# A change to a kernel

A Trainium2 kernel in Tile for eight cores. Each change is traced through the code before it is run; then its result is given, and at the end why.

## The inputs

From the reference program:

~~~python
D_MODEL = 2048
BATCH = 1
SEQ = 256
DEPTH = 1
MIX_WIDTH = D_MODEL
ATTN_WIDTH = MIX_WIDTH // 2
N_ATTN_HEADS = 8
HEAD_DIM = ATTN_WIDTH // N_ATTN_HEADS
ROT_DIM = HEAD_DIM // 4
ROPE_THETA = 500000.0
MOBA_BLOCK = 256
MOBA_TOPK = 3
Q_CHUNK = 32
REC_WIDTH = MIX_WIDTH - ATTN_WIDTH
N_REC_BLOCKS = 16
REC_BLOCK_DIM = REC_WIDTH // N_REC_BLOCKS
CONV_WIDTH = 4
RGLRU_C = 8.0
IN_COLS = 3 * ATTN_WIDTH + 2 * REC_WIDTH
D_FF = ((8 * D_MODEL // 3 + 127) // 128) * 128
FFN_HALF = 0.5
EPS = 1e-6
kernel_name = "macaron_moba_rglru_hybrid_layer"
_drawn_inputs = setup_float32
def setup_float32(seed: int = 0) -> dict:
    key = jax.random.key(0)
    ks = jax.random.split(key, 32)
    f32 = jnp.float32
    L = DEPTH
    def nrm(k, shape, scale):
        return jax.random.normal(k, shape, f32) * scale
    def gain(k, n):
        return 1.0 + 0.05 * jax.random.normal(k, (L, n), f32)
    a0 = jax.random.uniform(ks[13], (L, REC_WIDTH), f32, 0.9, 0.999)
    return {
        "x": nrm(ks[0], (BATCH, SEQ, D_MODEL), 1.0),
        "ffn1_pre_g": gain(ks[1], D_MODEL),
        "ffn1_w_gate_up": nrm(ks[2], (L, D_MODEL, 2 * D_FF), D_MODEL ** -0.5),
        "ffn1_w_down": nrm(ks[3], (L, D_FF, D_MODEL), D_FF ** -0.5),
        "ffn1_post_g": gain(ks[4], D_MODEL),
        "mix_pre_g": gain(ks[5], D_MODEL),
        "w_in": nrm(ks[6], (L, D_MODEL, IN_COLS), D_MODEL ** -0.5),
        "conv_w": nrm(ks[7], (L, CONV_WIDTH, REC_WIDTH), CONV_WIDTH ** -0.5),
        "conv_b": nrm(ks[8], (L, REC_WIDTH), 0.01),
        "rg_w_a": nrm(ks[9], (L, N_REC_BLOCKS, REC_BLOCK_DIM, REC_BLOCK_DIM), REC_BLOCK_DIM ** -0.5),
        "rg_b_a": nrm(ks[10], (L, REC_WIDTH), 0.01),
        "rg_w_x": nrm(ks[11], (L, N_REC_BLOCKS, REC_BLOCK_DIM, REC_BLOCK_DIM), REC_BLOCK_DIM ** -0.5),
        "rg_b_x": nrm(ks[12], (L, REC_WIDTH), 0.01),
        "rg_lambda": jnp.log(a0) - jnp.log1p(-a0),
        "attn_out_g": gain(ks[14], ATTN_WIDTH),
        "rec_out_g": gain(ks[15], REC_WIDTH),
        "w_out": nrm(ks[16], (L, MIX_WIDTH, D_MODEL), MIX_WIDTH ** -0.5),
        "mix_post_g": gain(ks[17], D_MODEL),
        "ffn2_pre_g": gain(ks[18], D_MODEL),
        "ffn2_w_gate_up": nrm(ks[19], (L, D_MODEL, 2 * D_FF), D_MODEL ** -0.5),
        "ffn2_w_down": nrm(ks[20], (L, D_FF, D_MODEL), D_FF ** -0.5),
        "ffn2_post_g": gain(ks[21], D_MODEL),
    }
def setup_float32(seed=0):
    import zlib
    import numpy as np
    out = dict(_drawn_inputs(seed))
    spreads = {}
    factors = {'conv_b': 3.109, 'rg_b_a': 42.243, 'rg_b_x': 26.089, 'ffn2_post_g': 3.493}
    for name, (base, spread) in spreads.items():
        noise = np.random.default_rng([zlib.crc32(name.encode()), seed]).standard_normal(out[name].shape)
        drawn = base * np.exp(spread * noise) if base else spread * noise
        out[name] = __import__('jax').numpy.asarray(drawn.astype(out[name].dtype))
    for name, factor in factors.items():
        out[name] = (out[name] * factor).astype(out[name].dtype)
    return out
def setup_inputs():
    return {k: jnp.asarray(v).astype(jnp.bfloat16) for k, v in setup_float32(0).items()}
~~~

## The kernel

This version passes the check below.

~~~python
import numpy as np
import ml_dtypes
from contextlib import ExitStack
import concourse.bass as bass
from concourse import mybir
C8 = ("core_a", "core_b", "hbm")
BF = mybir.dt.bfloat16
F32 = mybir.dt.float32
I32 = mybir.dt.int32
ACT = mybir.ActivationFunctionType
ALU = mybir.AluOpType
AX = mybir.AxisListType
ENG = mybir.EngineType
EPS = 1e-6
GROUPS = [list(range(8))]
def input_shard_spec():
    return {
        "ffn1_w_down": (None, C8, None),
        "ffn2_w_down": (None, C8, None),
        "w_out": (None, None, C8),
        "conv_w": (None, None, C8),
        "conv_b": (None, C8),
        "rg_w_a": (None, C8, None, None),
        "rg_b_a": (None, C8),
        "rg_w_x": (None, C8, None, None),
        "rg_b_x": (None, C8),
        "rg_lambda": (None, C8),
        "attn_out_g": (None, C8),
        "rec_out_g": (None, C8),
    }
def _consts():
    cb = np.zeros((128, 576), np.float32)
    cb[:, 0:128] = 1.0 / 2048
    q = np.arange(128)
    cb[:, 128:256] = np.where(q[None, :] > q[:, None], -1e30, 0.0)
    for m in range(16):
        cb[m + 16, 256 + m] = -1.0
        cb[m, 256 + 16 + m] = 1.0
    for p in range(128):
        cb[p, 288 + p % 16] = 1.0
        cb[p, 304 + 8 * (p % 16) + 7] = 1.0
    for c in range(8):
        cb[c, 440 + c:568:8] = 1.0
    cb[:, 570] = 1.0 / 1024
    cs = np.zeros((32, 512), np.float32)
    inv = 500000.0 ** (-np.arange(0, 32, 2, dtype=np.float32) / np.float32(32))
    ang = np.arange(256, dtype=np.float32)[None, :] * inv.astype(np.float32)[:, None]
    cs[:, 0:256] = np.concatenate([np.cos(ang), np.cos(ang)], 0)
    cs[:, 256:512] = np.concatenate([np.sin(ang), np.sin(ang)], 0)
    t = np.arange(128) // 8
    ct = ((t[:, None] == t[None, :]) / 2048.0).astype(np.float32)
    return cb.astype(ml_dtypes.bfloat16), cs, ct
def kernel(tc, ins, outs):
    nc = tc.nc
    V, S, T, G, Y = nc.vector, nc.scalar, nc.tensor, nc.gpsimd, nc.sync
    pid = nc.sync.partition_id()
    cb_np, cs_np, ct_np = _consts()
    cb_d = nc.inline_tensor(cb_np, name="cbf16")
    cs_d = nc.inline_tensor(cs_np, name="cossin")
    ct_d = nc.inline_tensor(ct_np, name="ctok")
    with ExitStack() as es:
        es.enter_context(tc.manual_schedule(engines={ENG.PE, ENG.Activation, ENG.DVE, ENG.Pool}))
        wp = es.enter_context(tc.sbuf_pool(name="wts", bufs=1))
        cp = es.enter_context(tc.sbuf_pool(name="cst", bufs=1))
        ap = es.enter_context(tc.sbuf_pool(name="act", bufs=1))
        sp = es.enter_context(tc.sbuf_pool(name="scr", bufs=2))
        pp = es.enter_context(tc.psum_pool(name="ps", bufs=1))
        ep = tc.alloc_tile_pool(name="early", bufs=1)
        def bank(tag, dt=F32):
            return pp.tile([128, 512 if dt == F32 else 1024], dt, tag=tag, bufs=3, name="bk" + tag)
        def sbank(dt=F32):
            return pp.tile([128, 512 if dt == F32 else 1024], dt, tag="s", bufs=2, name="sbk")
        dmas = []
        def wload(out, in_, depth=3):
            d = Y.dma_start(out, in_)
            if len(dmas) >= depth:
                tc.add_manual_dep(
                    d.ins, dmas[-depth].ins.name,
                    mybir.DependencyInfo(mybir.DependencyClass.Sync, mybir.DependencyReason.DATA),
                    reason="few loads in flight",
                )
            dmas.append(d)
            return d
        def lnexp_tables():
            S.add_instruction(mybir.InstLoadActFuncSet(name=nc.get_next_instruction_name(), ins=[], outs=[], act_func_set_id=6))
        vec = lambda n: ins[n].rearrange("o (k p) -> (o k) p", p=128)
        lnexp_tables()
        ident = cp.tile([128, 128], BF, name="ident")
        G.memset(ident[:], 0.0)
        G.affine_select(ident[:], ident[:], pattern=[[-1, 128]], compare_op=ALU.not_equal, fill=1.0, base=0, channel_multiplier=1)
        warm = ep.tile([128, 512], BF, name="warm")
        V.memset(warm[:], 0.0)
        epst = cp.tile([128, 1], F32, name="epst")
        V.memset(epst[:], EPS)
        dumt = cp.tile([128, 1], F32, name="dumt")
        onef = cp.tile([128, 128], F32, name="onef")
        V.memset(onef[:], 1.0)
        def touch(f):
            S.activation(dumt[:], epst[:], f)
        xt = [ep.tile([128, 2048], BF, tag="xt", bufs=2, name="xt") for h in range(2)]
        x0 = ins["x"][0]
        vg = cp.tile([16, 128], BF, name="vg1")
        Y.dma_start(xt[0][:, 0:1024], x0[0:128, 0:1024])
        Y.dma_start(vg[:], vec("ffn1_pre_g"))
        Y.dma_start(xt[0][:, 1024:2048], x0[0:128, 1024:2048])
        GU = {1: [], 2: []}
        def load_gu(n, k):
            W = ins[f"ffn{n}_w_gate_up"][0].rearrange("(k p) (t c) -> p k t c", p=128, t=2)
            w = wp.tile([128, 2, 688], BF, tag="wgu", bufs=16, name="wgu")
            wload(w[:], W[:, k, :, bass.ds(pid * 688, 688)])
            GU[n].append(w)
        wd = [wp.tile([128, 5, 512], BF, name=f"wd{c}") for c in range(4)]
        wdt = wp.tile([48, 2048], BF, name="wdt")
        def load_d(n):
            W = ins[f"ffn{n}_w_down"][0]
            wload(wdt[:], W[640:688, :])
            for c in range(4):
                for j0, j1 in ((0, 3), (3, 5)):
                    wload(wd[c][:, j0:j1], W[128 * j0:128 * j1, 512 * c:512 * c + 512].rearrange("(j p) f -> p j f", p=128))
        load_gu(1, 0)
        load_gu(1, 1)
        wload(xt[1][:], x0[128:256, :])
        for k in range(2, 16):
            load_gu(1, k)
        load_d(1)
        win = [wp.tile([128, 16, 128], BF, name=f"win{s}") for s in range(5)]
        WI = ins["w_in"][0].rearrange("(k p) (s c) -> p k s c", p=128, s=5)
        xo = cp.tile([32, 2048], BF, name="xo")
        for i, s in enumerate((3, 0, 1, 4, 2)):
            for b in range(4):
                wload(win[s][:, 4 * b:4 * b + 4], WI[:, 4 * b:4 * b + 4, s, bass.ds(pid * 128, 128)], 4)
            if i == 0:
                for h in range(2):
                    wload(xo[16 * h:16 * h + 16, :], x0[bass.ds(pid * 16 + 128 * h, 16), :], 4)
        wout = wp.tile([128, 16, 256], BF, name="wout")
        WO = ins["w_out"][0].rearrange("(k p) c -> p k c", p=128)
        for b in range(4):
            wload(wout[:, 4 * b:4 * b + 4], WO[:, 4 * b:4 * b + 4])
        cb = cp.tile([128, 576], BF, name="cb")
        cs = cp.tile([32, 512], F32, name="cs")
        ct = cp.tile([128, 128], F32, name="ct")
        par = cp.tile([128, 128], BF, name="par")
        G.memset(par[:], 0.0)
        wab = cp.tile([128, 2, 128], BF, name="wab")
        G.memset(wab[:], 0.0)
        for i, n in enumerate(["ffn1_post_g", "mix_pre_g", "mix_post_g", "ffn2_pre_g"]):
            G.dma_start(par[16 * i:16 * i + 16, :], vec(n))
        G.dma_start(par[80:84, :], ins["conv_w"][0])
        for i, n in enumerate(["conv_b", "rg_b_a", "rg_b_x", "rg_lambda", "attn_out_g", "rec_out_g"]):
            G.dma_start(par[84 + i:85 + i, :], ins[n][:, :])
        G.dma_start(cb[:], cb_d[:, :])
        for i, n in enumerate(["rg_w_a", "rg_w_x"]):
            for b in range(2):
                G.dma_start(wab[64 * b:64 * b + 64, i, 64 * b:64 * b + 64], ins[n][0, b])
        G.dma_start(cs[:], cs_d[:, :])
        G.dma_start(ct[:], ct_d[:, :])
        gf8 = cp.tile([8, 256], BF, name="gf8")
        G.dma_start(gf8[:], ins["ffn2_post_g"].rearrange("o (c f) -> (o c) f", c=8))
        ones = cb[:, 0:128]
        mask = cb[:, 128:256]
        rotm = cb[0:32, 256:288]
        sel = cb[:, 288:304]
        spread = lambda c: cb[:, 311 - c:439 - c]
        rep8 = cb[0:8, 440:568]
        onec = cb[:, 570:571]
        def two(shape, dt, name):
            return [ap.tile(shape, dt, name=f"{name}{h}") for h in range(2)]
        recv = [[ap.tile([128, 512], BF, name=f"rv{h}{c}") for c in range(4)] for h in range(2)]
        hAB = [ap.tile([128, 8, 16, 16], BF, name=f"hAB{h}") for h in range(2)]
        mg = two([128, 8, 258], BF, "mg")
        yr = two([128, 256], BF, "yr")
        fin = [hAB[h][:].rearrange("p r k a -> p r (k a)") for h in range(2)]
        shared = [t[:] for hh in recv for t in hh]
        shared += [t[:] for l in (mg, yr, hAB) for t in l]
        cc = es.enter_context(tc.collective(replica_groups=GROUPS, shared_outs=shared, sems=32))
        nsem = [0]
        def xfer(out, in_, **kw):
            s = cc.sems[nsem[0]]
            nsem[0] += 1
            inc = cc.remote_dma_broadcast_einops(out, in_, remote_sem=s, **kw)
            cc.wait_inc(s, inc, acquire=[out])
        A2A = "R (S a) f -> S (R a) f"
        def newton(v, shape, pool, tag, iters=2):
            y = pool.tile(shape, F32, tag=tag + "y", name="rsy")
            t = pool.tile(shape, F32, tag=tag + "t", name="rst")
            V.tensor_scalar(y.bitcast(I32)[:], v.bitcast(I32)[:], -0.5, 1597463007.0, ALU.mult, ALU.add)
            for _ in range(iters):
                V.tensor_tensor(t[:], y[:], y[:], ALU.mult)
                V.scalar_tensor_tensor(t[:], t[:], -0.5, v[:], ALU.mult, ALU.mult)
                V.scalar_tensor_tensor(y[:], t[:], 1.5, y[:], ALU.add, ALU.mult)
            return y
        def act_rsqrt(src, shape, tag, scale=1.0):
            l = sp.tile(shape, F32, tag=tag, name="lnt")
            S.activation(l[:], src, ACT.Ln, scale=scale, bias=epst[:])
            S.activation(l[:], l[:], ACT.Exp, scale=-0.5)
            return l
        wps = bank("g")
        for _ in range(7):
            T.matmul(wps[:], warm[:, 0:128], warm[:], start=True, stop=True)
        hT = [ep.tile([128, 16, 128], BF, name=f"hT1_{h}") for h in range(2)]
        g1 = cp.tile([128, 16], F32, name="g1")
        def x_in(h, q):
            tp = sbank(BF)
            for k in range(4):
                kk = 4 * q + k
                T.transpose(tp[:, 128 * k:128 * k + 128], xt[h][:, 128 * kk:128 * kk + 128], ident[:])
            V.tensor_tensor(
                hT[h][:, 4 * q:4 * q + 4, :], tp[:, 0:512].rearrange("p (k t) -> p k t", k=4),
                g1[:, 4 * q:4 * q + 4].unsqueeze(2).broadcast_to([128, 4, 128]), ALU.mult)
        vps = sbank(BF)
        T.transpose(vps[:, 0:16], vg[:], ident[0:16, 0:16])
        V.tensor_copy(g1[:], vps[:, 0:16])
        for q in range(4):
            x_in(0, q)
        def gu_mm(w, hsrc, k, banks):
            st, en = k == 0, k == 15
            b0, b1, b2 = banks
            plan = []
            for t in range(2):
                for j in range(4):
                    o = 256 * t + 128 * (j % 2)
                    plan.append(((b0, b1)[j // 2][:, o:o + 128], w[:, t, 128 * j:128 * j + 128], t == 0 and j % 2 == 0))
            plan.append((b2[:, 0:128], w[:, 0, 512:640], True))
            plan.append((b2[:, 128:256], w[:, 1, 512:640], False))
            mm = [(0.067, lambda o=o, lw=lw, f=f: T.matmul(o, lw, hsrc, start=st and f, stop=en, skip_group_check=True))
                  for o, lw, f in plan]
            mm += [(0.04, lambda t=t: T.matmul(b2[64 * t:64 * t + 48, 256:384], w[:, t, 640:688], hsrc, start=False, stop=en,
                                               skip_group_check=True, tile_position=(0, 64 * t))) for t in range(2)]
            return mm
        def ffn_evict(h, banks, rbc):
            b0, b1, b2 = banks
            hid = ap.tile([128, 6, 128], BF, tag=f"hid{h}", name="hid")
            def glu(g, u, out, parts, cols, mid=None):
                if rbc is not None:
                    gs = sp.tile([128, 256], F32, tag="gs", bufs=3, name="gs")
                    gs = gs[0:parts, 0:cols]
                    if cols == 256:
                        V.tensor_tensor(gs.rearrange("p (j t) -> p j t", j=2), g.rearrange("p (j t) -> p j t", j=2),
                                        rbc[0:parts].unsqueeze(1).broadcast_to([parts, 2, 128]), ALU.mult)
                    else:
                        V.tensor_tensor(gs, g, rbc[0:parts], ALU.mult)
                    g = gs
                if mid is None:
                    th = sp.tile([128, 256], F32, tag="th", bufs=3, name="th")
                    mid = th[0:parts, 0:cols]
                S.activation(mid, g, ACT.Silu)
                yield
                V.tensor_tensor(out, mid, u, ALU.mult)
                yield
            th2 = sp.tile([128, 128], F32, tag="th2", bufs=1, name="th2")
            gl = [glu(bk[:, 0:256], bk[:, 256:512], hid[:, 2 * bi:2 * bi + 2, :].rearrange("p j t -> p (j t)"), 128, 256)
                  for bi, bk in ((0, b0), (1, b1))]
            gl.append(glu(b2[:, 0:128], b2[:, 128:256], hid[:, 4, :], 128, 128))
            gl.append(glu(b2[0:48, 256:384], b2[64:112, 256:384], hid[0:48, 5, :], 48, 128, th2[64:112, :]))
            next(gl[0])
            for i in range(4):
                if i < 3:
                    next(gl[i + 1])
                next(gl[i])
            return hid
        def down_items(h, hid, c, scale):
            st = {}
            sc = scale if scale is not None else 1.0
            def mm(j):
                if j == 0:
                    st["bk"] = bank("g")
                if j < 5:
                    T.matmul(st["bk"][:], hid()[:, j, :], wd[c][:, j, :], start=j == 0, stop=False)
                else:
                    T.matmul(st["bk"][:], hid()[0:48, 5, :], wdt[:, 512 * c:512 * c + 512], start=False, stop=True)
            def evict():
                part = sp.tile([128, 512], BF, tag="part", bufs=4, name="part")
                V.tensor_scalar(part[:, 0:256], st["bk"][:, 0:256], sc, None, ALU.mult)
                S.activation(part[:, 256:512], st["bk"][:, 256:512], ACT.Copy, scale=sc)
                xfer(recv[h][c][:], part[:], rearrange=A2A)
            return [(0.263, lambda j=j: mm(j)) for j in range(6)] + [(0, evict)]
        def run(items):
            for _, f in items:
                f()
        queue = []
        def fill(us):
            while queue and us > 0:
                c, f = queue.pop(0)
                f()
                us -= c
        bck = lambda t: t[:].unsqueeze(1).broadcast_to([128, 16, 16])
        bca = lambda col: col.unsqueeze(2).broadcast_to([128, 16, 16])
        def stats(sq):
            ps = sbank()
            for k in range(16):
                T.matmul(ps[:, 0:16], ones, sq[:, 16 * k:16 * k + 16], start=k == 0, stop=k == 15)
            return act_rsqrt(ps[:, 0:16], [128, 16], "lnn")
        def norm_chain(fps, fview, gview, oview, gpre, xres, xnew, hout):
            sq = sp.tile([128, 256], BF, tag="sq", name="sq")
            S.activation(sq[:], fps, ACT.Square)
            fg = sp.tile([128, 16, 16], F32, tag="fg", name="fg")
            V.tensor_tensor(oview(fg), fview, gview, ALU.mult)
            yield
            r = stats(sq)
            V.tensor_tensor(fg[:], fg[:], bck(r), ALU.mult)
            V.tensor_tensor(xnew[:], fg[:], xres[:], ALU.add)
            sq2 = sp.tile([128, 256], BF, tag="sq", name="sq")
            S.activation(sq2[:], xnew[:].rearrange("p k a -> p (k a)"), ACT.Square)
            hg = sp.tile([128, 16, 16], F32, tag="hg", bufs=1, name="hg")
            V.tensor_tensor(hg[:], xnew[:], bca(gpre), ALU.mult)
            yield
            r2 = stats(sq2)
            hm = sp.tile([128, 16, 16], BF, tag="hm", name="hm")
            V.tensor_tensor(hm[:], hg[:], bck(r2), ALU.mult)
            xfer(hout[:], hm[:], repeat="R p k a -> S p R k a")
            yield
        def ffn1_norm(h):
            ps = sbank()
            for k in range(16):
                T.matmul(ps[:, 16 * k:16 * k + 16], recv[h][k // 4][:, 128 * (k % 4):128 * (k % 4) + 128], sel,
                         start=True, stop=True)
            yield from norm_chain(ps[:, 0:256], ps[:, 0:256].rearrange("p (k a) -> p k a", k=16), bca(gpost1[:]),
                                  lambda t: t[:], gmixpre, xres_[h], x1[h], hAB[h])
        def mix_norm(h):
            jr = lambda v: v.rearrange("p (r j) a -> p j r a", j=2)
            ps = sbank()
            for j in range(2):
                T.matmul(ps[:, 128 * j:128 * j + 128], yr[h][:, 128 * j:128 * j + 128], ident[:], start=True, stop=True)
            yield from norm_chain(ps[:, 0:256], ps[:, 0:256].rearrange("p (j r a) -> p j r a", j=2, r=8), jr(bca(gmixpost)),
                                  lambda t: jr(t[:]), g2pre, x1[h], x2[h], hAB[h])
        rtok, rbc = [], []
        def x_stats(h):
            ssq = sp.tile([128, 2], F32, tag="ssq", name="ssq")
            junk = sp.tile([128, 1024], BF, tag="junk", bufs=1, name="junk")
            for i in range(2):
                S.activation(junk[:], xt[h][:, 1024 * i:1024 * i + 1024], ACT.Square, accum_out=ssq[:, i:i + 1])
            l = sp.tile([128, 1], F32, tag="ssl", name="ssl")
            S.activation(l[:], ssq[:, 0:1], ACT.Identity, bias=ssq[:, 1:2])
            r = cp.tile([128, 1], F32, name=f"rtok{h}")
            S.activation(r[:], l[:], ACT.Ln, scale=1.0 / 2048, bias=epst[:])
            S.activation(r[:], r[:], ACT.Exp, scale=-0.5)
            dg = sp.tile([128, 128], F32, tag="dg", name="dg")
            S.activation(dg[:], ident[:], ACT.Copy, scale=r[:])
            rtok.append(r)
            yield
            ps = sbank()
            T.matmul(ps[:, 0:128], onef[:], dg[:], start=True, stop=True)
            rb = cp.tile([128, 128], F32, name=f"rbc{h}")
            V.tensor_copy(rb[:], ps[:, 0:128])
            rbc.append(rb)
            yield
        prm = cp.tile([128, 128], F32, name="prm")
        gpost1 = cp.tile([128, 16], F32, name="gpost1")
        spm = cp.tile([128, 4], F32, name="spm")
        m4 = cp.tile([128, 1], F32, name="m4")
        bh = cp.tile([128, 2], F32, name="bh")
        cdg = cp.tile([128, 4, 128], BF, name="cdg")
        gfin = cp.tile([128, 256], F32, name="gfin")
        xres_ = [cp.tile([128, 16, 16], F32, name=f"xres{h}") for h in range(2)]
        gmixpre, gmixpost, g2pre = prm[:, 16:32], prm[:, 32:48], prm[:, 48:64]
        cbias, gat, grc = prm[:, 84:85], prm[:, 88:89], prm[:, 89:90]
        def params():
            pps = sbank(BF)
            T.transpose(pps[:, 0:128], par[:], ident[:])
            V.tensor_copy(prm[:], pps[:, 0:128])
            lam = prm[:, 87:88]
            V.tensor_scalar(spm[:, 0:1], lam, -1.0, None, ALU.mult)
            V.tensor_tensor(spm[:, 1:2], spm[:, 0:1], lam, ALU.min)
            S.activation(spm[:, 1:2], spm[:, 1:2], ACT.Exp)
            S.activation(spm[:, 2:3], spm[:, 1:2], ACT.Ln, bias=1.0)
            touch(ACT.Silu)
            V.tensor_scalar(spm[:, 0:1], spm[:, 0:1], 0.0, None, ALU.max)
            V.tensor_scalar(gpost1[:], prm[:, 0:16], 0.5, None, ALU.mult)
            V.tensor_scalar(bh[:], prm[:, 85:87], 0.5, None, ALU.mult)
            for j in range(4):
                V.tensor_scalar(cdg[:, j, :], ident[:], prm[:, 80 + j:81 + j], None, ALU.mult)
            V.tensor_tensor(spm[:, 0:1], spm[:, 0:1], spm[:, 2:3], ALU.add)
            V.tensor_scalar(m4[:], spm[:, 0:1], -4.0, None, ALU.mult)
        gub = [[bank(t) for _ in range(3)] for t in "gb"]
        hid = [None, None]
        xs0 = x_stats(0)
        next(xs0)
        for k in range(16):
            run(gu_mm(GU[1][k], hT[0][:, k, :], k, gub[0]))
            if 2 <= k < 6:
                x_in(1, k - 2)
            if k == 6:
                xs1 = x_stats(1)
                next(xs1)
                next(xs0)
            if k == 10:
                next(xs1)
            if k == 13:
                params()
            queue += gu_mm(GU[1][k], hT[1][:, k, :], k, gub[1])
            if 4 <= k < 15:
                fill(0.3)
        hid[0] = ffn_evict(0, gub[0], rbc[0][:])
        def glu1():
            hid[1] = ffn_evict(1, gub[1], rbc[1][:])
            touch(ACT.Tanh)
        lnexp_tables()
        fill(2.0)
        for c in range(4):
            run(down_items(0, lambda: hid[0], c, rtok[0][:]))
            if c < 3:
                fill(0.4)
        queue.append((0, glu1))
        for c in range(4):
            queue += down_items(1, lambda: hid[1], c, rtok[1][:])
        x1 = [cp.tile([128, 16, 16], F32, name=f"x1_{h}") for h in range(2)]
        x2 = [cp.tile([128, 16, 16], F32, name=f"x2_{h}") for h in range(2)]
        def own_x():
            xps = sbank(BF)
            for k in range(16):
                T.transpose(xps[:, 32 * k:32 * k + 32], xo[:, 128 * k:128 * k + 128], ident[0:32, 0:32])
            for h in range(2):
                V.tensor_copy(xres_[h][:], xps[:, 0:512].rearrange("p (k a) -> p k a", k=16)[:, :, 16 * h:16 * h + 16])
        own_x()
        n0 = ffn1_norm(0)
        fill(2.2)
        next(n0)
        fill(0.45)
        next(n0)
        fill(1.3)
        next(n0)
        fill(2.5)
        while hid[1] is None:
            fill(0.01)
        for k in range(16):
            load_gu(2, k)
        n1 = ffn1_norm(1)
        xf = {}
        xz = ap.tile([128, 16, 136], BF, name="xz")
        def own_tok(h):
            if h == 0:
                G.memset(xz[:], 0.0)
                gps = sbank()
                T.matmul(gps[:, 0:256], rep8, gf8[:], start=True, stop=True)
                V.tensor_scalar(gfin[:], gps[:, 0:256], 0.5, None, ALU.mult)
            G.tensor_copy(xz[:].rearrange("p k (a c) -> p k a c", c=8)[:, :, 0:16, 7], x2[h][:])
            ps = sbank()
            for kk in range(2):
                for c in range(8):
                    T.matmul(ps[:, 128 * kk:128 * kk + 128], xz[:, 2 * c + kk, 7 - c:135 - c], ident[:],
                             start=c == 0, stop=c == 7)
            xf[h] = cp.tile([128, 256], F32, name=f"xf{h}")
            S.copy(xf[h][:], ps[:, 0:256])
        ep.release()
        mp = es.enter_context(tc.sbuf_pool(name="mix", bufs=2, reuse_waits="tile"))
        xrb = mp.tile([128, 260], BF, bufs=1, name="xrb")
        V.memset(xrb[:, 0:3], 0.0)
        hrec = mp.tile([128, 256], F32, bufs=1, name="hrec")
        qk, vt = [], []
        v3 = lambda o: o.rearrange("p (r a) -> p r a", r=8)
        def proj(h, s, out):
            for k in range(16):
                T.matmul(v3(out), win[s][:, k, :], hAB[h][:, :, k, :], start=k == 0, stop=k == 15)
        def mixer(h):
            t0 = 128 * h
            nk = 128 * (h + 1)
            sc = 128.0 ** -0.5
            msg = ap.tile([128, 258], BF, name=f"msg{h}")
            mt = lambda shape, dt, tag, bufs=2: mp.tile(shape, dt, tag=tag, bufs=bufs, name=tag)
            xcb, xc = mt([128, 128], BF, "xcb"), mt([128, 128], F32, "xc")
            qkb = mp.tile([128, 2, 128], BF, bufs=1, name=f"qk{h}")
            ro = mt([32, 2, 2, 128], F32, "ro")
            tr = mt([128, 2, 128], F32, "tr")
            tv, av = mt([128, 128], F32, "tv"), mt([128, 128], F32, "av")
            gr, gq = mt([128, 128], F32, "gr"), mt([128, 128], F32, "gq")
            w2, uv = mt([128, 128], F32, "w2"), mt([128, 128], F32, "uv")
            mx = mt([128, 4], F32, "mx")
            pf, pb, pT = mt([128, 256], F32, "pf"), mt([128, 256], BF, "pb"), mt([128, 256], BF, "pT")
            vT = mt([128, 128], BF, "vT")
            vb = mp.tile([128, 128], BF, bufs=1, name=f"v{h}")
            rc = mt([128, 128], F32, "rc")
            sqr, sqa = mt([128, 128], BF, "sqr"), mt([128, 128], BF, "sqa")
            qk.append(qkb)
            vt.append(vb)
            st = {}
            def p_xr():
                bx = bank("b")
                proj(h, 3, bx[:, 0:128])
                S.copy(xrb[:, 3 + t0:3 + t0 + 128], bx[:, 0:128])
            def p_q():
                st["qk"] = bank("b")
                proj(h, 0, st["qk"][:, 0:128])
                bc = bank("b")
                for j in range(4):
                    T.matmul(bc[:, 0:128], cdg[:, j, :], xrb[:, t0 + j:t0 + j + 128], start=j == 0, stop=j == 3)
                S.activation(xcb[:], bc[:, 0:128], ACT.Identity, bias=cbias)
                V.tensor_scalar(xc[:], bc[:, 0:128], cbias, None, ALU.add)
            def p_k():
                bqk = st["qk"]
                proj(h, 1, bqk[:, 128:256])
                S.copy(qkb[:].rearrange("p s t -> p (s t)"), bqk[:, 0:256])
                cos = cs[:, t0:t0 + 128].unsqueeze(1).broadcast_to([32, 2, 128])
                V.tensor_tensor(ro[:, 0], bqk[0:32, 0:256].rearrange("p (s t) -> p s t", s=2), cos, ALU.mult)
            def gates():
                bgt = bank("b")
                for i in range(2):
                    T.matmul(bgt[:, 128 * i:128 * i + 128], wab[:, i, :], xcb[:], start=True, stop=True)
                for i in range(2):
                    S.activation(tr[:, i, :], bgt[:, 128 * i:128 * i + 128], ACT.Tanh, scale=0.5, bias=bh[:, i:i + 1])
                S.activation(tv[:], tr[:, 0, :], ACT.Tanh, scale=m4[:], bias=m4[:])
                S.activation(av[:], tr[:, 0, :], ACT.Exp, scale=m4[:], bias=m4[:])
            def rope():
                brt = sbank()
                T.matmul(brt[0:32, 0:256], rotm, qkb[0:32].rearrange("p s t -> p (s t)"), start=True, stop=True)
                sin = cs[:, 256 + t0:256 + t0 + 128].unsqueeze(1).broadcast_to([32, 2, 128])
                V.tensor_tensor(ro[:, 1], brt[0:32, 0:256].rearrange("p (s t) -> p s t", s=2), sin, ALU.mult)
                V.tensor_tensor(qkb[0:32], ro[:, 0], ro[:, 1], ALU.add)
            def p_gr():
                bg = bank("b")
                proj(h, 4, bg[:, 0:128])
                S.copy(gr[:], bg[:, 0:128])
                G.tensor_tensor(gq[:], gr[:], gr[:], ALU.mult)
                G.tensor_scalar(gq[:], gq[:], 0.044715, 1.0, ALU.mult, ALU.add)
                G.tensor_tensor(gq[:], gq[:], gr[:], ALU.mult)
            def p_v():
                bv = bank("b")
                proj(h, 2, bv[:, 0:128])
                S.copy(vT[:], bv[:, 0:128])
            def v_tok():
                bvt = sbank(BF)
                T.transpose(bvt[:, 0:128], vT[:], ident[:])
                S.copy(vb[:], bvt[:, 0:128])
            def mult():
                V.scalar_tensor_tensor(w2[:], tv[:], -1.0, tv[:], ALU.add, ALU.mult)
                V.scalar_tensor_tensor(uv[:], tr[:, 1, :], 1.0, xc[:], ALU.add, ALU.mult)
                V.scalar_tensor_tensor(uv[:], tv[:], -0.5 * 2.0 ** 0.5, uv[:], ALU.mult, ALU.mult)
                st["rm"] = newton(w2, [128, 128], mp, "rm")
                V.tensor_tensor(uv[:], uv[:], st["rm"][:], ALU.mult)
            def scores():
                bs = bank("b")
                if h == 1:
                    T.matmul(bs[:, 0:128], qkb[:, 0, :], qk[0][:, 1, :], start=True, stop=True)
                T.matmul(bs[:, t0:t0 + 128], ident[:], mask, start=True, stop=False)
                T.matmul(bs[:, t0:t0 + 128], qkb[:, 0, :], qkb[:, 1, :], start=False, stop=True)
                V.tensor_reduce(mx[:, 0:1], bs[:, 0:nk], AX.X, ALU.max)
                V.tensor_scalar(mx[:, 1:2], mx[:, 0:1], -sc, None, ALU.mult)
                S.activation(pf[:, 0:nk], bs[:, 0:nk], ACT.Exp, scale=sc, bias=mx[:, 1:2], accum_out=mx[:, 2:3])
            def probs():
                V.reciprocal(mx[:, 3:4], mx[:, 2:3])
                V.tensor_scalar(pb[:, 0:nk], pf[:, 0:nk], mx[:, 3:4], None, ALU.mult)
            def probs_t():
                bt = bank("b", BF)
                for b in range(h + 1):
                    T.transpose(bt[:, 128 * b:128 * b + 128], pb[:, 128 * b:128 * b + 128], ident[:])
                S.copy(pT[:, 0:nk], bt[:, 0:nk])
            def gelu():
                S.activation(gq[:], gq[:], ACT.Tanh, scale=0.7978845608028654)
            def rec():
                V.tensor_tensor_scan(hrec[:, t0:t0 + 128], av[:], uv[:], 0.0 if h == 0 else hrec[:, t0 - 1:t0],
                                     ALU.mult, ALU.add)
                V.scalar_tensor_tensor(gq[:], gq[:], 1.0, gr[:], ALU.add, ALU.mult)
                V.scalar_tensor_tensor(rc[:], gq[:], 0.5, hrec[:, t0:t0 + 128], ALU.mult, ALU.mult)
                S.activation(sqr[:], rc[:], ACT.Square)
                V.tensor_scalar(msg[:, 128:256], rc[:], grc, None, ALU.mult)
            def attend():
                bo = bank("b")
                for b in range(h + 1):
                    T.matmul(bo[:, 0:128], vt[b][:], pT[:, 128 * b:128 * b + 128], start=b == 0, stop=b == h)
                S.activation(sqa[:], bo[:, 0:128], ACT.Square)
                V.tensor_scalar(msg[:, 0:128], bo[:, 0:128], gat, None, ALU.mult)
            def send():
                s2 = sbank()
                T.matmul(s2[:, 1:2], sqr[:], onec, start=True, stop=True)
                T.matmul(s2[:, 0:1], sqa[:], onec, start=True, stop=True)
                V.tensor_copy(msg[:, 256:258], s2[:, 0:2])
                xfer(mg[h][:], msg[:], repeat="R p f -> S p R f")
            return locals()
        def out_proj(h):
            bo = bank("gb"[h])
            for i in range(2):
                for r in range(8):
                    T.matmul(bo[:, 256 * i:256 * i + 256], mg[h][:, r, 128 * i:128 * i + 128], wout[:, 8 * i + r, :],
                             start=r == 0, stop=r == 7)
            tot = mp.tile([128, 2], F32, tag="tot", name="tot")
            V.tensor_reduce(tot[:], mg[h][:, :, 256:258].rearrange("p r s -> p s r"), AX.X, ALU.add)
            V.tensor_scalar(tot[:], tot[:], EPS, None, ALU.add)
            ry = newton(tot, [128, 2], mp, "ry")
            ya = mp.tile([128, 256], F32, tag="ya", bufs=1, name="ya")
            S.activation(ya[:], bo[:, 0:256], ACT.Copy, scale=ry[:, 0:1])
            yb = mp.tile([128, 256], BF, tag="yb", name="yb")
            V.scalar_tensor_tensor(yb[:], bo[:, 256:512], ry[:, 1:2], ya[:], ALU.mult, ALU.add)
            xfer(yr[h][:], yb[:], rearrange=A2A)
        m0, m1 = mixer(0), mixer(1)
        do = lambda m, names: [m[n]() for n in names.split()]
        do(m0, "p_xr")
        fill(1.0)
        do(m0, "p_q")
        fill(0.8)
        do(m0, "p_k gates")
        fill(0.6)
        do(m0, "rope mult")
        fill(1.0)
        do(m0, "p_gr scores")
        fill(100)
        do(m0, "probs gelu")
        load_d(2)
        lnexp_tables()
        do(m0, "rec probs_t")
        next(n1)
        do(m0, "p_v v_tok attend send")
        next(n1)
        next(n1)
        do(m1, "p_xr")
        out_proj(0)
        n0 = mix_norm(0)
        do(m1, "p_q")
        next(n0)
        do(m1, "p_k")
        next(n0)
        do(m1, "p_gr")
        next(n0)
        touch(ACT.Tanh)
        do(m1, "p_v gates rope v_tok mult")
        own_tok(0)
        hid2 = [None, None]
        after = {1: "scores", 3: "probs gelu rec", 4: "probs_t", 6: "attend", 7: "send"}
        for h in range(2):
            bks = [bank("gb"[h]) for _ in range(3)]
            for k in range(16):
                run(gu_mm(GU[2][k], hAB[h][:, :, k, :], k, bks))
                if h == 0:
                    do(m1, after.get(k, ""))
                    if k == 7:
                        lnexp_tables()
                    if k == 11:
                        out_proj(1)
                        n1 = mix_norm(1)
                    if k == 14:
                        next(n1)
            if h == 0:
                next(n1)
                next(n1)
                touch(ACT.Silu)
            hid2[h] = ffn_evict(h, bks, None)
        lnexp_tables()
        fp = mp
        def finish(h):
            bf_ = bank("b")
            for c in range(8):
                T.matmul(bf_[:, 0:256], spread(c), recv[h][c // 2][:, 256 * (c % 2):256 * (c % 2) + 256],
                         start=c == 0, stop=c == 7)
            jk = fp.tile([128, 256], BF, tag="jk", name="jk")
            fs = fp.tile([128, 1], F32, tag="fs", name="fs")
            S.activation(jk[:], bf_[:, 0:256], ACT.Square, accum_out=fs[:])
            fg = fp.tile([128, 256], F32, tag="fgf", name="fgf")
            V.tensor_tensor(fg[:], bf_[:, 0:256], gfin[:], ALU.mult)
            yield
            bst = sbank()
            T.matmul(bst[:, 0:1], ct[:], fs[:], start=True, stop=True)
            rf = act_rsqrt(bst[:, 0:1], [128, 1], "lnf")
            ob = fp.tile([128, 256], BF, tag="ob", name="ob")
            V.scalar_tensor_tensor(ob[:], fg[:], rf[:], xf[h][:], ALU.mult, ALU.add)
            xfer(fin[h], ob[:], repeat="R p f -> S p R f")
            od = outs[0][0][128 * h:128 * h + 128].rearrange("(r a) (c f) -> (a c) r f", r=8, c=8)
            for i in range(2):
                (nc.sync, nc.scalar)[i if h else 0].dma_start(od[:, 4 * i:4 * i + 4], fin[h][:, 4 * i:4 * i + 4, :])
            yield
        for c in range(4):
            queue += down_items(0, lambda: hid2[0], c, None)
        for c in range(4):
            queue += down_items(1, lambda: hid2[1], c, None)
        fill(4 * 1.57 + 2.6)
        f0 = finish(0)
        next(f0)
        fill(0.7)
        next(f0)
        fill(100)
        own_tok(1)
        for _ in finish(1):
            pass
~~~

## The check

Each version is built for the chip and then run in the instruction-level simulator with its race detector on. The run must end, and the outputs must be finite and agree with the reference within bounds. A version can fail by a data race, a semaphore race, a deadlock, NaN or inf, wrong values, a read of memory that it has not written, or a refusal by the build. The simulator fills memory that was never written with NaN and refuses most reads of bytes that still belong to an earlier tile. Tile gives a tile its slot at its first write; tiles of one tag take their slots in the order in which the code first writes them, while other ready work may be reordered; a deadlock over slots is found when the kernel is built.

## Change 1, to the kernel above

~~~diff
--- before.py
+++ after.py
@@ -222,11 +222,12 @@
                     plan.append(((b0, b1)[j // 2][:, o:o + 128], w[:, t, 128 * j:128 * j + 128], t == 0 and j % 2 == 0))
             plan.append((b2[:, 0:128], w[:, 0, 512:640], True))
             plan.append((b2[:, 128:256], w[:, 1, 512:640], False))
-            mm = [(0.067, lambda o=o, lw=lw, f=f: T.matmul(o, lw, hsrc, start=st and f, stop=en, skip_group_check=True))
-                  for o, lw, f in plan]
-            mm += [(0.04, lambda t=t: T.matmul(b2[64 * t:64 * t + 48, 256:384], w[:, t, 640:688], hsrc, start=False, stop=en,
-                                               skip_group_check=True, tile_position=(0, 64 * t))) for t in range(2)]
-            return mm
+            return [(0.067, lambda o=o, lw=lw, f=f: T.matmul(o, lw, hsrc, start=st and f, stop=en, skip_group_check=True))
+                    for o, lw, f in plan]
+        def gu_tail(ws, hsrc, k0, k1, bk):
+            return [(0.042, lambda k=k, t=t: T.matmul(bk[64 * t:64 * t + 48, 256:384], ws[k][:, t, 640:688], hsrc(k), start=False,
+                                                      stop=k == 15, skip_group_check=True, tile_position=(0, 64 * t)))
+                    for k in range(k0, k1) for t in range(2)]
         def ffn_evict(h, banks, rbc):
             b0, b1, b2 = banks
             hid = ap.tile([128, 6, 128], BF, tag=f"hid{h}", name="hid")
@@ -261,19 +262,25 @@
         def down_items(h, hid, c, scale):
             st = {}
             sc = scale if scale is not None else 1.0
+            two = c == 3
+            cuts = ((0, 256), (256, 512)) if two else ((0, 512),)
             def mm(j):
                 if j == 0:
-                    st["bk"] = bank("g")
-                if j < 5:
-                    T.matmul(st["bk"][:], hid()[:, j, :], wd[c][:, j, :], start=j == 0, stop=False)
-                else:
-                    T.matmul(st["bk"][:], hid()[0:48, 5, :], wdt[:, 512 * c:512 * c + 512], start=False, stop=True)
+                    st["bk"] = [bank("g") for _ in cuts]
+                for (c0, c1), bk in zip(cuts, st["bk"]):
+                    w = wd[c][:, j, c0:c1] if j < 5 else wdt[:, 512 * c + c0:512 * c + c1]
+                    hh = hid()[:, j, :] if j < 5 else hid()[0:48, 5, :]
+                    T.matmul(bk[:, 0:c1 - c0], hh, w, start=j == 0, stop=j == 5)
             def evict():
                 part = sp.tile([128, 512], BF, tag="part", bufs=4, name="part")
-                V.tensor_scalar(part[:, 0:256], st["bk"][:, 0:256], sc, None, ALU.mult)
-                S.activation(part[:, 256:512], st["bk"][:, 256:512], ACT.Copy, scale=sc)
+                bk = st["bk"]
+                if c % 2 == 0 or two:
+                    V.tensor_scalar(part[:, 0:cuts[0][1]], bk[0][:, 0:cuts[0][1]], sc, None, ALU.mult)
+                if c % 2 == 1:
+                    c0 = 256 if two else 0
+                    S.activation(part[:, c0:512], bk[-1][:, 0:512 - c0], ACT.Copy, scale=sc)
                 xfer(recv[h][c][:], part[:], rearrange=A2A)
-            return [(0.263, lambda j=j: mm(j)) for j in range(6)] + [(0, evict)]
+            return [(0.28, lambda j=j: mm(j)) for j in range(6)] + [(0, evict)]
         def run(items):
             for _, f in items:
                 f()
@@ -334,7 +341,11 @@
             r = cp.tile([128, 1], F32, name=f"rtok{h}")
             S.activation(r[:], l[:], ACT.Ln, scale=1.0 / 2048, bias=epst[:])
             S.activation(r[:], r[:], ACT.Exp, scale=-0.5)
-            dg = sp.tile([128, 128], F32, tag="dg", name="dg")
+            if h == 1:
+                for i in range(2):
+                    S.activation(xt[1][:, 1024 * i:1024 * i + 1024], xt[1][:, 1024 * i:1024 * i + 1024], ACT.Copy, scale=r[:])
+                return
+            dg = sp.tile([128, 128], F32, tag="dg", bufs=1, name="dg")
             S.activation(dg[:], ident[:], ACT.Copy, scale=r[:])
             rtok.append(r)
             yield
@@ -376,33 +387,37 @@
         xs0 = x_stats(0)
         next(xs0)
         for k in range(16):
+            if k == 1:
+                for _ in x_stats(1):
+                    pass
             run(gu_mm(GU[1][k], hT[0][:, k, :], k, gub[0]))
-            if 2 <= k < 6:
-                x_in(1, k - 2)
-            if k == 6:
-                xs1 = x_stats(1)
-                next(xs1)
+            if k == 3:
                 next(xs0)
-            if k == 10:
-                next(xs1)
+            if 5 <= k < 9:
+                x_in(1, k - 5)
             if k == 13:
                 params()
             queue += gu_mm(GU[1][k], hT[1][:, k, :], k, gub[1])
-            if 4 <= k < 15:
-                fill(0.3)
+            if k % 4 == 3:
+                if k < 15:
+                    run(gu_tail(GU[1], lambda k: hT[0][:, k, :], k - 3, k + 1, gub[0][2]))
+                queue += gu_tail(GU[1], lambda k: hT[1][:, k, :], k - 3, k + 1, gub[1][2])
+            if 9 <= k < 15:
+                fill(0.25)
+        run(gu_tail(GU[1], lambda k: hT[0][:, k, :], 12, 16, gub[0][2]))
         hid[0] = ffn_evict(0, gub[0], rbc[0][:])
         def glu1():
-            hid[1] = ffn_evict(1, gub[1], rbc[1][:])
-            touch(ACT.Tanh)
+            hid[1] = ffn_evict(1, gub[1], None)
+            touch(ACT.Exp)
         lnexp_tables()
-        fill(2.0)
+        fill(1.3)
         for c in range(4):
             run(down_items(0, lambda: hid[0], c, rtok[0][:]))
             if c < 3:
-                fill(0.4)
+                fill(0.3)
         queue.append((0, glu1))
         for c in range(4):
-            queue += down_items(1, lambda: hid[1], c, rtok[1][:])
+            queue += down_items(1, lambda: hid[1], c, None)
         x1 = [cp.tile([128, 16, 16], F32, name=f"x1_{h}") for h in range(2)]
         x2 = [cp.tile([128, 16, 16], F32, name=f"x2_{h}") for h in range(2)]
         def own_x():
@@ -583,55 +598,57 @@
         m0, m1 = mixer(0), mixer(1)
         do = lambda m, names: [m[n]() for n in names.split()]
         do(m0, "p_xr")
+        fill(0.8)
+        do(m0, "p_q")
+        fill(0.5)
+        do(m0, "p_k gates")
+        fill(0.5)
+        do(m0, "rope p_gr mult scores")
         fill(1.0)
-        do(m0, "p_q")
+        do(m0, "p_v probs gelu")
+        lnexp_tables()
+        do(m0, "probs_t v_tok rec attend")
         fill(0.8)
-        do(m0, "p_k gates")
-        fill(0.6)
-        do(m0, "rope mult")
-        fill(1.0)
-        do(m0, "p_gr scores")
+        do(m0, "send")
         fill(100)
-        do(m0, "probs gelu")
         load_d(2)
-        lnexp_tables()
-        do(m0, "rec probs_t")
+        out_proj(0)
         next(n1)
-        do(m0, "p_v v_tok attend send")
+        n0 = mix_norm(0)
+        next(n0)
         next(n1)
+        next(n0)
         next(n1)
-        do(m1, "p_xr")
-        out_proj(0)
-        n0 = mix_norm(0)
-        do(m1, "p_q")
-        next(n0)
-        do(m1, "p_k")
-        next(n0)
-        do(m1, "p_gr")
         next(n0)
         touch(ACT.Tanh)
-        do(m1, "p_v gates rope v_tok mult")
+        do(m1, "p_xr p_q p_k gates p_gr rope p_v scores mult")
         own_tok(0)
         hid2 = [None, None]
-        after = {1: "scores", 3: "probs gelu rec", 4: "probs_t", 6: "attend", 7: "send"}
+        after = {0: "probs gelu v_tok probs_t", 2: "rec attend", 3: "send"}
         for h in range(2):
             bks = [bank("gb"[h]) for _ in range(3)]
             for k in range(16):
                 run(gu_mm(GU[2][k], hAB[h][:, :, k, :], k, bks))
                 if h == 0:
                     do(m1, after.get(k, ""))
-                    if k == 7:
+                    if k == 3:
                         lnexp_tables()
-                    if k == 11:
+                    if k == 9:
                         out_proj(1)
                         n1 = mix_norm(1)
-                    if k == 14:
+                    if k == 12:
                         next(n1)
+                    if k == 13:
+                        next(n1)
+                    if k == 15:
+                        next(n1)
+                        touch(ACT.Silu)
+            run(gu_tail(GU[2], lambda k: hAB[h][:, :, k, :], 0, 16, bks[2]))
+            hid2[h] = ffn_evict(h, bks, None)
             if h == 0:
-                next(n1)
-                next(n1)
-                touch(ACT.Silu)
-            hid2[h] = ffn_evict(h, bks, None)
+                for c in range(4):
+                    queue += down_items(0, lambda: hid2[0], c, None)
+                fill(3 * 1.68)
         lnexp_tables()
         fp = mp
         def finish(h):
@@ -655,11 +672,10 @@
             for i in range(2):
                 (nc.sync, nc.scalar)[i if h else 0].dma_start(od[:, 4 * i:4 * i + 4], fin[h][:, 4 * i:4 * i + 4, :])
             yield
-        for c in range(4):
-            queue += down_items(0, lambda: hid2[0], c, None)
+        fill(100)
         for c in range(4):
             queue += down_items(1, lambda: hid2[1], c, None)
-        fill(4 * 1.57 + 2.6)
+        fill(2.0)
         f0 = finish(0)
         next(f0)
         fill(0.7)
~~~

### Trace

1. The diff, in order.
   - `gu_mm` loses its two 48-column matmuls. `gu_tail` issues them later, into columns 256:384 of the third bank.
   - `down_items`: `c == 3` takes two banks of tag "g". Eviction goes to VectorE for c=0,2, to ScalarE for c=1, and is split for c=3.
   - `x_stats(1)` now scales `xt[1]` in place and returns. `dg` gets `bufs=1`.
   - FFN1 loop: `x_stats(1)` moves to k=1, `x_in(1, ·)` to k=5..8, tails run every fourth k, and fills start at k=9. `glu1` passes `None` and touches Exp; the second down projection has scale `None`.
   - Mixer section: m0 is reordered, `out_proj(0)` is hoisted, and the steps of `n1` and `n0` alternate. m1 is regrouped.
   - FFN2 loop: new `after` points, tails after k=15, and h=0 down items queued before the h=1 matmuls.
   - Tail of the kernel: `fill(100)`, then the h=1 down items and `fill(2.0)`.

2. `gu_tail` and the written bits. Could a tail add onto stale data? At k=0 `(b2[:, 0:128], …, True)` has start set on all 128 partitions. The Trainium skill's PSUM page says this clears the bits of the whole 2 KiB bank over the written quadrants. The first tail of h=0 comes at k=3, so k=0 overwrites columns 256:384 and k=1..15 accumulate. For h=1 the queue holds the k=0 main matmuls ahead of the first tails. In FFN2 all 32 tails follow k=15's main matmuls. The last h=0 tails, 12..15, run before `ffn_evict(0, …)`. For h=1 they are queued at k=15, ahead of `glu1`. The sums are whole.

3. `hT[1]` and the weights. `x_in(1, k - 5)` writes q=0..3 at k=5..8, and the first fill that pops an h=1 matmul is at k=9. `load_gu(2, k)` reuses the 16 "wgu" slots only after `while hid[1] is None`, and every queued tail stands ahead of `glu1`. Writers come first for `hT[1]`, readers for the weights.

4. Scaling of h=1. Is the scale applied once too often or too seldom? `xt[1]` is multiplied by `r` before the transposes, so gate and up are both normalised. `rbc` becomes `None` and the down scale 1.0. Earlier the gate took `rbc[1]` and the up factor came through `rtok[1]`; the two agree apart from a bf16 rounding. The Square passes read `xt[1]` ahead of the in-place copies on the same engine. `rtok` and `rbc` now have one entry each, and only index 0 is read.

5. `down_items`. The local name `two` hides the helper only inside this function. c=0: one bank, VectorE writes `part[:, 0:512]`. c=1: `c0 = 0`, ScalarE writes 0:512. c=3: VectorE writes 0:256 from the first bank and ScalarE 256:512 from the second one's columns 0:256. At c=3 the two banks need the slots of c=0 and c=1 out of three, and both evictions stand earlier in the code. The weight slices are 256 wide to match. This agrees.

6. m0's new order. `rec` needs `uv` (`mult`), `av` (`gates`) and `gq` (`gelu`), all called earlier. `attend` needs `vb` (`v_tok`) and `pT` (`probs_t`), both called earlier. Of the "b" banks, only `st["qk"]` outlives its function, and that ends at `p_k`. All five `proj(0, …)` precede `send`, so remote rewrites of `hAB[0]` by `mix_norm(0)` still depend on messages sent after those reads.

7. Alternating `n1` and `n0`. The new calls in sequence: `out_proj(0)`, `next(n1)`, `n0 = mix_norm(0)`, `next(n0)`, `next(n1)`, `next(n0)`, `next(n1)`, `next(n0)`. Each chain has three steps, split by the yields of `norm_chain`:
   - s1: `sq`, `fg`.
   - s2: `stats(sq)`, `xnew`, `sq2`, `hg` written.
   - s3: `stats(sq2)`, then `V.tensor_tensor(hm[:], hg[:], bck(r2), ALU.mult)` reads `hg`.

   So the emitted order is n1.s1, n0.s1, n1.s2, n0.s2, n1.s3, n0.s3. Which tiles live across a yield, and how many slots do they have?
   - `fg`: pool default 2. n1 and n0 hold one each, which fits.
   - `sq`: two slots. n1.s1 takes slot 0 and n0.s1 slot 1. n1's `sq2` needs slot 0, last read by the stats matmuls earlier in n1.s2. n0's `sq2` needs slot 1, read by its own stats just before. This fits too.
   - `hg`: `sp.tile([128, 16, 16], F32, tag="hg", bufs=1, name="hg")`, one slot.

8. `hg` traced. n1.s2 executes `V.tensor_tensor(hg[:], xnew[:], bca(gpre), ALU.mult)` and takes the only slot; its last reader is the `hm` product in n1.s3. Next comes n0.s2 with the same line for a new tile of tag "hg". Its first write needs the slot, and so waits for n1's `hm` product. That product is emitted in n1.s3, after n0.s2, on the same engine V. Can VectorE run it ahead of the blocked write? `tc.manual_schedule(engines={ENG.PE, ENG.Activation, ENG.DVE, ENG.Pool})` names DVE, so its instructions keep the code's order, and the Trainium skill describes VectorE's queue as strict FIFO. The write of n0's `hg` waits for an instruction behind it on its own queue. This is a cycle, independent of timing and data.

9. Did the earlier code have the same overlap? There both remaining `next(n1)` calls ran before `n0 = mix_norm(0)`, and n0's three steps then ran with no step of n1 between. The former n1 (`hg` read in its s3) was finished first, so one slot sufficed. The interleaving is new, and no hunk alters `bufs=1` on "hg".

10. Remaining places. In the FFN2 loop `mix_norm(1)` steps at k=12, 13 and 15, alone, with one `hg`. Queued h=0 down items use "g", whose three banks `ffn_evict(0, bks, None)` has read; h=1 gate/up uses "b", and `out_proj(1)`'s "b" bank is evicted within its call. `fill(100)` precedes the h=1 down items. `fin[0]` overlays `hAB[0]`, but `finish(0)` needs `recv[0]` from every core, sent after that core's tails read `hAB[0]`. The number of transfers is unchanged at 26 of 32 semaphores. None of these places shows a further fault.

11. Weighing. The only fault found is the single "hg" slot wanted by n0.s2 while n1.s3, later on the same in-order engine, still has to read the old tile. It is certain on every schedule that honours the manual order, and slot waits are resolved when the kernel is built, so it precedes any numeric comparison. The forecast is a deadlock over the "hg" slot, reported during the build.

Verdict before the run: it deadlocks (chance of passing: 5 in 100).

### Result

The version deadlocked.

~~~text
concourse.bass_interp.DeadlockException: Deadlock detected!
Tile hg_1355 (needed by I-1356, InstTensorTensor from kernel.py::312) is waiting for a slot of tag 'hg' (without tag= or offset=, a tile's tag is its name) of pool 'scr' (bufs=1); all of that tag's slots are held by hg_1329.
If the tiles on a line above must be live at the same time, raise bufs= for their tag or give some of them another tag.
Core 0, ins I-1378, InstTensorTensor from kernel.py::316 deadlocked waiting for instruction I-1356, InstTensorTensor from kernel.py::312 to start in instruction I-1378
Core 0, ins I-1379, InstRemoteDMABroadcastHostgenTriggerAnt from kernel.py::180 deadlocked waiting for instruction I-1378, InstTensorTensor from kernel.py::316 to complete in instruction I-1379
Core 0, ins I-1380, InstRemoteWaitInc from kernel.py::181 deadlocked waiting for instruction I-1379, InstRemoteDMABroadcastHostgenTriggerAnt from kernel.py::180 to complete in instruction I-1380
Core 0, ins I-1402, InstTensorTensor from kernel.py::316 deadlocked waiting for instruction I-1356, InstTensorTensor from kernel.py::312 to complete in instruction I-1402
Core 0, ins I-1402, InstTensorTensor from kernel.py::316 deadlocked waiting for instruction I-1378, InstTensorTensor from kernel.py::316 to start in instruction I-1402
Core 0, ins I-1403, InstRemoteDMABroadcastHostgenTriggerAnt from kernel.py::180 deadlocked waiting for instruction I-1402, InstTensorTensor from kernel.py::316 to complete in instruction I-1403
Core 0, ins I-1403, InstRemoteDMABroadcastHostgenTriggerAnt from kernel.py::180 deadlocked waiting for instruction I-1380, InstRemoteWaitInc from kernel.py::181 to start in instruction I-1403
Core 0, ins I-1404, InstRemoteWaitInc from kernel.py::181 deadlocked waiting for instruction I-1403, InstRemoteDMABroadcastHostgenTriggerAnt from kernel.py::180 to complete in instruction I-1404
[cut]
~~~

## Trying a fix

Steps 7 and 8 found this fault: tile hg_1355, needed by I-1356 at line 312, waits for the one slot that hg_1329 holds, and I-1378 at line 316, the reader in n1.s3, waits for I-1356. The message is cut after I-1404. Two live tiles need two slots.

~~~diff
--- before.py
+++ after.py
@@ -309,5 +309,5 @@
             sq2 = sp.tile([128, 256], BF, tag="sq", name="sq")
             S.activation(sq2[:], xnew[:].rearrange("p k a -> p (k a)"), ACT.Square)
-            hg = sp.tile([128, 16, 16], F32, tag="hg", bufs=1, name="hg")
+            hg = sp.tile([128, 16, 16], F32, tag="hg", bufs=2, name="hg")
             V.tensor_tensor(hg[:], xnew[:], bca(gpre), ALU.mult)
             yield
~~~

With two slots the second chain writes its own "hg" while the first chain's product is still pending, and the interleaving stays. The extra slot costs 1024 bytes per partition. The change freed the same amount: 512 from the second "dg" slot and 512 from the unused second "rbc" tile, so the total is that of the passing kernel. The tags "sq", "fg", "lnn" and "hm" already have two slots. A fault hidden behind the deadlock remains the main risk. Chance of passing: 87 in 100.

The patched version passed the check.

The pass confirms that a second "hg" slot cures the deadlock and that the forecast's space total fits; the patched version was not run on a chip. The patch adds no order and undoes no part of the change: the alternation of `n1` and `n0` stays. It gives up 1024 bytes per partition of SBUF. The printed code shows no other place to mend.

## Why change 1 failed

A tile's slot goes to the next tile of its tag only after the old tile's last reader. Where the tag has one slot, and that reader and the new tile's first write are on one engine that keeps the code's order, the reader must stand ahead of the write. The message gives the slot rule, and the `manual_schedule` line with the printed program order gives the rest. Before the change, the last two `next(n1)` calls preceded `n0 = mix_norm(0)`, so `bufs=1` sufficed.

On a chip. The build stops while the instructions are being ordered, so no program exists and nothing reaches a chip.

The trace in hindsight. The forecast was right. Steps 7 and 8 decided it: the call sequence was written out, `fg` and `sq` were shown to fit in two slots, and `hg` was followed to its single slot. Recounted, the six steps run n1, n0, n1, n0, n1, n0, and the 26 transfers hold (16 down, 4 norm, 2 send, 2 out_proj, 2 finish). Step 8 read the kept order of VectorE from `manual_schedule`, whose inner working is not printed; the message's "to start" wait agrees with it. The patched version keeps every other hunk and passes, which settles the doubts closed in steps 2 to 6 and 10 as far as the check goes.

To carry over. When generator steps of two chains are interleaved, list every tile that lives across a yield and compare the number held at once with its tag's `bufs`. On an in-order engine, a write that waits for a slot whose last reader comes later on that engine never starts.
